# A change to a kernel

A Trainium2 kernel in Tile for eight cores. Each change is traced through the code before it is run; then its result is given, and at the end why.

## The inputs

From the reference program:

~~~python
D_MODEL = 1024
BATCH = 1
SEQ = 512
DEPTH = 1
D_RNN = 1280
N_RNN_BLOCKS = 10
RNN_BLOCK = D_RNN // N_RNN_BLOCKS
RNN_CONV_WIDTH = 4
LRU_C = 8.0
N_HEADS = 8
HEAD_DIM = 128
D_ATTN = N_HEADS * HEAD_DIM
Q_BLOCK = 128
D_FF = 3 * D_MODEL
FFN_CONV_WIDTH = 3
RMS_EPS = 1e-6
SPLIT_SIZES = (D_RNN, D_RNN, D_ATTN, D_ATTN, D_ATTN, N_HEADS, 2 * D_MODEL)
D_IN = sum(SPLIT_SIZES)
N_MOD = 6
kernel_name = "hybrid_rglru_fox_convffn_adaln"
_drawn_inputs = setup_float32
def setup_float32(seed: int = 0) -> dict:
    key = jax.random.key(0)
    ks = iter(jax.random.split(key, 40))
    nrm = lambda shape, s: jax.random.normal(next(ks), shape, jnp.float32) * s
    L = DEPTH
    a0 = jax.random.uniform(next(ks), (L, D_RNN), jnp.float32, 0.9, 0.999)
    return {
        "x": nrm((BATCH, SEQ, D_MODEL), 1.0),
        "c": nrm((BATCH, D_MODEL), 1.0),
        "w_ada": nrm((L, D_MODEL, N_MOD * D_MODEL), D_MODEL ** -0.5),
        "b_ada": nrm((L, N_MOD * D_MODEL), 0.01),
        "g_norm1": 1.0 + nrm((L, D_MODEL), 0.02),
        "w_in": nrm((L, D_MODEL, D_IN), D_MODEL ** -0.5),
        "w_rnn_conv": nrm((L, RNN_CONV_WIDTH, D_RNN), RNN_CONV_WIDTH ** -0.5),
        "b_rnn_conv": nrm((L, D_RNN), 0.01),
        "w_lru_a": nrm((L, N_RNN_BLOCKS, RNN_BLOCK, RNN_BLOCK), RNN_BLOCK ** -0.5),
        "b_lru_a": nrm((L, D_RNN), 0.01),
        "w_lru_i": nrm((L, N_RNN_BLOCKS, RNN_BLOCK, RNN_BLOCK), RNN_BLOCK ** -0.5),
        "b_lru_i": nrm((L, D_RNN), 0.01),
        "lru_lambda": jnp.log(a0) - jnp.log1p(-a0),
        "b_fgate": 3.0 + nrm((L, N_HEADS), 0.1),
        "w_proj_rnn": nrm((L, D_RNN, D_MODEL), D_RNN ** -0.5),
        "w_proj_attn": nrm((L, D_ATTN, D_MODEL), D_ATTN ** -0.5),
        "w_out": nrm((L, D_MODEL, D_MODEL), D_MODEL ** -0.5),
        "g_norm2": 1.0 + nrm((L, D_MODEL), 0.02),
        "w_ffn_up": nrm((L, D_MODEL, 2 * D_FF), D_MODEL ** -0.5),
        "w_ffn_conv": nrm((L, FFN_CONV_WIDTH, D_FF), FFN_CONV_WIDTH ** -0.5),
        "b_ffn_conv": nrm((L, D_FF), 0.01),
        "w_ffn_down": nrm((L, D_FF, D_MODEL), D_FF ** -0.5),
        "w_ada_final": nrm((D_MODEL, 2 * D_MODEL), D_MODEL ** -0.5),
        "b_ada_final": nrm((2 * D_MODEL,), 0.01),
        "g_final": 1.0 + nrm((D_MODEL,), 0.02),
    }
def setup_float32(seed=0):
    import zlib
    import numpy as np
    out = dict(_drawn_inputs(seed))
    spreads = {}
    factors = {'b_ada': 3.691,
     'g_norm1': 5.088,
     'b_rnn_conv': 8.0,
     'b_lru_a': 35.389,
     'b_lru_i': 31.582,
     'b_fgate': 64.0,
     'g_norm2': 4.952,
     'b_ffn_conv': 37.322,
     'b_ada_final': 5.46,
     'g_final': 9.714}
    for name, (base, spread) in spreads.items():
        noise = np.random.default_rng([zlib.crc32(name.encode()), seed]).standard_normal(out[name].shape)
        drawn = base * np.exp(spread * noise) if base else spread * noise
        out[name] = __import__('jax').numpy.asarray(drawn.astype(out[name].dtype))
    for name, factor in factors.items():
        out[name] = (out[name] * factor).astype(out[name].dtype)
    return out
def setup_inputs():
    return {k: jnp.asarray(v).astype(jnp.bfloat16) for k, v in setup_float32(0).items()}
~~~

## The kernel

This version passes the check below. Parts that the changes do not touch are left out, as marked.

~~~python
import concourse.bass as bass
from concourse import mybir
from concourse.libnrt import PhysicalAddress, logical_to_physical_core_id
from concourse.replica_groups import get_dma_mask_from_physical
BF = mybir.dt.bfloat16
F32 = mybir.dt.float32
ALU = mybir.AluOpType
ACT = mybir.ActivationFunctionType
EPS = 1e-6
def input_shard_spec():
    return {}
def kernel(tc, ins, outs):
    nc = tc.nc
    V, S, P, T, Y = nc.vector, nc.scalar, nc.gpsimd, nc.tensor, nc.sync
    G = [list(range(8))]
    ds = bass.ds
    out = outs[0]
    EN = mybir.EngineType
    with (
        tc.sbuf_pool(name="w", bufs=1) as wp,
        tc.sbuf_pool(name="a", bufs=1) as ap_,
        tc.psum_pool(name="ps", bufs=6) as psp,
        tc.psum_pool(name="pq", bufs=2) as psq,
    ):
        def wt(shape, name, dt=BF):
            return wp.tile(shape, dt, name=name)
        def at0(shape, name, dt=BF):
            return ap_.tile(shape, dt, name=name)
        def et(shape, name, dt=BF):
            return ep.tile(shape, dt, name=name)
        def pst(shape=(128, 512), dt=F32):
            return psp.tile(list(shape), dt, name="ps", tag="ps")
        def psu(shape=(128, 512), dt=F32):
            return psq.tile(list(shape), dt, name="pq", tag="pq")
# ... lines 35 to 37 left out
        yr_g = [at0([128, 8, 256], f"yr_g{h}") for h in range(2)]
        yl_g = [at0([128, 512], f"yl_g{j}") for j in range(2)]
        mt_g = [at0([128, 8, 256], f"mt_g{h}") for h in range(2)]
        mod2 = at0([128, 8, 4], "mod2", F32)
        h2x = [at0([128, 8, 256], f"h2x{h}") for h in range(2)]
# ... lines 43 to 49 left out
        ident = wt([128, 192], "ident")
# ... lines 51 to 69 left out
        def table(func):
            S.activation(dmy[:, dmi[0]:dmi[0] + 1], cst[:, 2:3], func)
            dmi[0] += 1
# ... lines 73 to 75 left out
        for t in range(4):
            Y.dma_start(out=xt[t][:], in_=ins["x"][0, t * 128:(t + 1) * 128, :])
        pid = Y.partition_id()
        vid = V.partition_id()
        s4 = pid // 4
        mb = pid + 1 + s4
        lloc = (pid % 4) * 16
        lbase = s4 * 640 + lloc
        vs4 = vid // 4
        vmb = vid + 1 + vs4
        vloc = (vid % 4) * 16
        prm1 = wt([8, 128], "prm1")
        S.dma_start(out=prm1[:], in_=ins["c"].rearrange("o (r p) -> (o r) p", p=128))
        prmg = wt([8, 128], "prmg")
        S.dma_start(out=prmg[:], in_=ins["g_norm1"].rearrange("o (r p) -> (o r) p", p=128))
        table(ACT.Tanh)
        prm2 = wt([80, 128], "prm2")
        P.dma_start(out=prm2[0:40, :], in_=ins["w_rnn_conv"].rearrange("o k (b p) -> (o k b) p", p=128))
        for i, nm in enumerate(("b_rnn_conv", "b_lru_a", "b_lru_i", "lru_lambda")):
            P.dma_start(out=prm2[40 + 10 * i:50 + 10 * i, :], in_=ins[nm].rearrange("o (b p) -> (o b) p", p=128))
        wada = ins["w_ada"].rearrange("o (k p) n -> p (o k) n", p=128)
        wa1 = wt([128, 8, 256], "wa1")
        Y.dma_start(out=wa1[:], in_=wada[:, :, ds(pid * 256, 256)])
        prmb = wt([2, 128], "prmb")
        Y.dma_start(out=prmb[:], in_=ins["b_ada"][:, ds(pid * 256, 256)].rearrange("o (r p) -> (o r) p", p=128))
        win = ins["w_in"].rearrange("o (k p) n -> p (o k) n", p=128)
        def lw(name, off, n):
            t = wt([128, 8, n], name)
            Y.dma_start(out=t[:], in_=win[:, :, ds(off, n)])
            return t
        wxm = lw("wxm", mb * 128, 128)
        wxl = wt([128, 8, 128], "wxl")
        wgf = wt([128, 8, 33], "wgf")
        wq = wt([128, 8, 128], "wq")
        bfl = wt([128, 1], "bfl")
        wup = [[wt([128, 8, 128 + 128 * b], f"wup{i}{b}") for b in range(2)] for i in range(2)]
        with tc.collective(
            replica_groups=G,
            shared_outs=[t[:] for t in (mod1, *ya_g, *yr_g, *yl_g, *mt_g, mod2, *h2x, ss_g, x1h, mod3, *dn_g[0], *dn_g[1])],
            sems=22,
        ) as cc:
            sem_i = [0]
            def xch(dst, src, acq, **kw):
                sm = cc.sems[sem_i[0]]
                sem_i[0] += 1
                cc.remote_dma_broadcast_einops(dst, src, remote_sem=sm, **kw)
                cc.wait_inc(sm, 16, acquire=acq)
            def to_first(pairs):
# ... lines 124 to 126 left out
                for arm in tc.SwitchCoreId([EN.Pool], n=128):
# ... lines 128 to 131 left out
                    for (dst, src), sm in zip(pairs, sms):
                        cc.remote_dma(dst[:, r, :], src[:], remote_sem=sm, pid=pa.pnc, routing_id=pa.rid, dma_engine_mask=mask)
                    if r == 0:
                        inc = sum(bin(get_dma_mask_from_physical(phys(arm.logical + i, 0), p0)).count("1") for i in range(8))
                        for (dst, src), sm in zip(pairs, sms):
                            cc.wait_inc(sm, inc, acquire=[dst[:]])
            def warm(n):
                pw = psu()
                for i in range(n):
                    T.matmul(pw[:], wz[:, 0:128], wz[:], start=True, stop=True)
            def gate(ap):
                V.memset(ap, 0.0)
            ep_cm = tc.sbuf_pool(name="early", bufs=1)
            ep = ep_cm.__enter__()
            warm(3)
            ss1 = at0([128, 4], "ss1", F32)
            r1 = at0([128, 4], "r1", F32)
# ... lines 149 to 151 left out
            def sumsq(t):
                if t % 2:
                    S.activation(sqj[1][:], xt[t][:], ACT.Square, accum_out=ss1[:, t:t + 1])
                else:
                    V.tensor_tensor_reduce(sqj[0][:], xt[t][:], xt[t][:], 1.0, 0.0, ALU.mult, ALU.add, ss1[:, t:t + 1])
            def norm(t):
                V.reciprocal(r1[:, t:t + 2], r1[:, t:t + 2])
                for tt in (t, t + 1):
                    if tt == 3:
                        S.activation(xn[tt][:], xt[tt][:], ACT.Copy, scale=r1[:, tt:tt + 1])
                    else:
                        V.tensor_scalar(xn[tt][:], xt[tt][:], r1[:, tt:tt + 1], None, ALU.mult)
            def trans(t):
                for k in range(8):
                    T.transpose(pxt[k // 2][:, k % 2, t * 128:(t + 1) * 128], xn[t][:, k * 128:(k + 1) * 128], ident[:, 0:128])
            def root(t):
                S.activation(r1[:, t:t + 2], ss1[:, t:t + 2], ACT.Sqrt, scale=1.0 / 1024, bias=cst[:, 0:1])
# ... lines 169 to 180 left out
            V.tensor_tensor(csil[:, :, 1], cs[:], csil[:, :, 0], ALU.subtract)
            def gemv(pm, j, w):
                for k in range(8):
                    T.matmul(pm[:, j, :], w(k), csil[:, k, :], start=k == 0, stop=k == 7)
            def bc(v, n, m=8):
                return v.unsqueeze(2).to_broadcast([128, m, n])
            warm(12)
            sumsq(1)
            sumsq(2)
# ... lines 190 to 193 left out
            trans(0)
            pb_ = psu([128, 10], BF)
            T.transpose(pb_[:, 0:8], prmg[:], ident[0:8, 0:8])
            T.transpose(pb_[:, 8:10], prmb[:], ident[0:2, 0:2])
            pm = psu([128, 2, 2])
            for j in range(2):
                gemv(pm, j, lambda k: wa1[:, k, j * 128:(j + 1) * 128])
            norm(2)
            bcr = at0([128, 2], "bcr", F32)
            V.tensor_copy(bcr[:], pb_[:, 8:10])
            m1 = at0([128, 2], "m1", F32)
            V.scalar_tensor_tensor(m1[:], pm[:, :, 0], 0.5, bcr[:], ALU.mult, ALU.add)
            V.scalar_tensor_tensor(m1[:], pm[:, :, 1], 0.5, m1[:], ALU.mult, ALU.add)
            xch(mod1[:], m1[:], [mod1[:]], repeat="R p c -> S p R c")
            gate(wxl[:, 0:1, 0:1])
            Y.dma_start(out=wxl[:], in_=win[:, :, ds(s4 * 640, 128)])
            trans(1)
            V.tensor_copy(pr1[:, 8:16], pb_[:, 0:8])
            trans(2)
            trans(3)
            pt2 = psu([128, 80], BF)
            T.transpose(pt2[:], prm2[:], ident[0:80, 0:80])
            warm(3)
            m1v = mod1[:].rearrange("p r c -> p (r c)")
            s1 = at0([128, 8], "s1", F32)
            V.scalar_tensor_tensor(s1[:], m1v[:, 8:16], 1.0, pr1[:, 8:16], ALU.add, ALU.mult)
            for k in (0, 2, 1, 3, 4, 6, 5, 7):
                if k // 2 % 2:
                    S.activation(hx[k][:], pxt[k // 2][:, k % 2, :], ACT.Identity, scale=s1[:, k:k + 1], bias=m1v[:, k:k + 1])
                else:
                    V.tensor_scalar(hx[k][:], pxt[k // 2][:, k % 2, :], s1[:, k:k + 1], m1v[:, k:k + 1], ALU.mult, ALU.add)
            Y.dma_start(out=wq[:], in_=win[:, :, ds(pid * 128 + 2560, 128)])
            for j in range(2):
                Y.dma_start(out=wgf[:, :, 16 * j:16 * j + 16], in_=win[:, :, ds(lbase + 1280 + 64 * j, 16)])
            Y.dma_start(out=wgf[:, :, 32:33], in_=win[:, :, ds(pid + 5632, 1)])
            Y.dma_start(out=bfl[:], in_=ins["b_fgate"][0:1, ds(pid, 1)].to_broadcast([128, 1]))
            wlm = wt([128, 2, 128], "wlm")
            wll = wt([128, 2, 192], "wll")
            for i, nm in ((0, "w_lru_a"), (1, "w_lru_i")):
                wsrc = ins[nm].rearrange("o b c d -> c (o b) d")
                Y.dma_start(out=wlm[:, i, :], in_=wsrc[:, ds(mb, 1), :].rearrange("c b d -> c (b d)"))
                Y.dma_start(out=wll[:, i, 0:128], in_=wsrc[:, ds(s4 * 5, 1), :].rearrange("c b d -> c (b d)"))
            wk = lw("wk", pid * 128 + 3584, 128)
            wv = lw("wv", pid * 128 + 4608, 128)
            wgm = lw("wgm", mb * 128 + 1280, 128)
            wmg = wt([128, 2, 8, 128], "wmg")
            for j in range(2):
                Y.dma_start(out=wmg[:, j, :, :], in_=win[:, :, ds(pid * 128 + 5640 + 1024 * j, 128)])
            wpr = wt([128, 8, 128], "wpr")
            wprs = ins["w_proj_rnn"].rearrange("o (k p) n -> p (o k) n", p=128)
            for i in range(2):
                Y.dma_start(out=wpr[:, 4 * i:4 * i + 4, :], in_=wprs[:, 5 * i + 1:5 * i + 5, ds(pid * 128, 128)])
            wpl = wt([128, 2, 128], "wpl")
            for a in range(2):
                Y.dma_start(out=wpl[64 * a:64 * a + 64, :, :],
                            in_=ins["w_proj_rnn"][0, a * 640:a * 640 + 128, ds(pid * 128, 128)].rearrange("(j p) n -> p j n", j=2))
            wpa = wt([128, 8, 128], "wpa")
            Y.dma_start(out=wpa[:], in_=ins["w_proj_attn"].rearrange("o (k p) n -> p (o k) n", p=128)[:, :, ds(pid * 128, 128)])
            prm3 = wt([40, 128], "prm3")
            P.memset(prm3[:], 0.0)
            Y.dma_start(out=prm3[0:4, :], in_=ins["b_ada"][:, ds(pid * 512 + 2048, 512)].rearrange("o (r p) -> (o r) p", p=128))
            Y.dma_start(out=prm3[4:6, :], in_=ins["b_ada_final"][ds(pid * 256, 256)].rearrange("(r p) -> r p", p=128))
            wa2 = wt([128, 8, 512], "wa2")
            for i in range(2):
                Y.dma_start(out=wa2[:, 4 * i:4 * i + 4, :], in_=wada[:, 4 * i:4 * i + 4, ds(pid * 512 + 2048, 512)])
            Y.dma_start(out=prm3[8:16, :], in_=ins["g_norm2"].rearrange("o (r p) -> (o r) p", p=128))
            Y.dma_start(out=prm3[16:24, :], in_=ins["g_final"].rearrange("(r p) -> r p", p=128))
            for i in range(3):
                Y.dma_start(out=prm3[24 + 3 * i:27 + 3 * i, :], in_=ins["w_ffn_conv"][0, i:i + 1, ds(pid * 384, 384)].rearrange("o (r p) -> (o r) p", p=128))
            Y.dma_start(out=prm3[33:36, :], in_=ins["b_ffn_conv"][:, ds(pid * 384, 384)].rearrange("o (r p) -> (o r) p", p=128))
            xci = wt([128, 4, 128], "xci")
            for t in range(4):
                V.tensor_copy(xci[:, t, :], xt[t][:, ds(vid * 128, 128)])
            wo = wt([128, 8, 128], "wo")
            Y.dma_start(out=wo[:], in_=ins["w_out"].rearrange("o (k p) n -> p (o k) n", p=128)[:, :, ds(pid * 128, 128)])
            wups = ins["w_ffn_up"].rearrange("o (k p) n -> p (o k) n", p=128)
            def load_up(b, i, k=slice(0, 8)):
                Y.dma_start(out=wup[i][b][:, k, :], in_=wups[:, k, ds(pid * 384 + 3072 * i + 128 * b, 128 + 128 * b)])
            def wu(i, j, k):
                return wup[i][0][:, k, :] if j == 0 else wup[i][1][:, k, (j - 1) * 128:j * 128]
            table(ACT.Softplus)
            pr2a = at0([128, 8, 10], "pr2a")
            V.tensor_copy(pr2a[:], pt2[:].rearrange("p (q b) -> p q b", b=10))
            pr2 = at0([128, 16], "pr2", F32)
            V.tensor_copy(pr2[:, 0:8].unsqueeze(2), pr2a[:, :, ds(vmb, 1)])
            V.tensor_copy(pr2[:, 8:16].unsqueeze(2), pr2a[:, :, ds(vs4 * 5, 1)])
            plb = at0([128, 3], "plb")
            V.tensor_copy(plb[:], pr2[:, 13:16])
            wl96 = wt([128, 96], "wl96")
            V.tensor_copy(wl96[:, 64:96].rearrange("p (j r) -> p j r", j=2),
                          ident[:, ds(vloc, 128)].rearrange("p (j r) -> p j r", j=2)[:, :, 0:16])
            hba = at0([128, 2], "hba", F32)
            V.tensor_scalar(hba[:], pr2[:, 5:7], 0.5, None, ALU.mult)
            sp = at0([128, 1], "sp", F32)
            S.activation(sp[:], pr2[:, 7:8], ACT.Softplus, scale=-1.0)
            ch = at0([128, 1], "ch", F32)
            V.tensor_scalar(ch[:], sp[:], -4.0, None, ALU.mult)
            bflf = at0([128, 1], "bflf", F32)
            V.tensor_copy(bflf[:], bfl[:])
            def hk(k):
                return hx[k][:]
            def zmm_p(ps, w, ks, n=128):
                for k in ks:
                    T.matmul(ps[0:n, :], w(k), hk(k), start=k == 0, stop=k == 7)
            def zmm(w, n=128):
                ps = pst()
                zmm_p(ps, w, range(8), n)
                return ps
            def conv_rnn(ps, i, E, mid=None, mid2=None):
                xp = et([128, 515], f"xp{i}")
                P.memset(xp[:, 0:3], 0.0)
                S.activation(xp[:, 3:515], ps[:], ACT.Copy)
                acc = et([128, 512], f"xacc{i}", F32)
                xc = et([128, 512], f"xc{i}")
                tap = lambda k: pr2[:, 8 * i + k:8 * i + k + 1]
                E.tensor_scalar(acc[:], xp[:, 3:515], tap(3), pr2[:, 8 * i + 4:8 * i + 5], ALU.mult, ALU.add)
                for k in (2, 1):
# ... lines 311 to 330 left out
            chl = at0([32, 1], "chl", F32)
            V.tensor_scalar(chl[:], spl[:], -4.0, None, ALU.mult)
            pq_ = zmm(lambda k: wq[:, k, :])
            pgl = pst([128, 4, 33])
            for t in range(4):
                for k in range(8):
                    T.matmul(pgl[:, t, :], hk(k)[:, t * 128:t * 128 + 128], wgf[:, k, :], start=k == 0, stop=k == 7)
            fz = at0([128, 4], "fz", F32)
            V.tensor_scalar(fz[:], pgl[:, :, 32], bflf[:], None, ALU.add)
            glr = et([128, 4, 32], "glr", F32)
            V.tensor_copy(glr[:], pgl[:, :, 0:32])
# ... lines 342 to 346 left out
            Fs = et([128, 512], "Fs", F32)
            pk_ = zmm(lambda k: wk[:, k, :])
            def rnn_t(n, ga, gi, i, hb):
                ta = et([n, 512], f"ta{i}", F32)
                ti = et([n, 512], f"ti{i}")
                S.activation(ta[:], ga, ACT.Tanh, scale=0.5, bias=hb[:, 0:1])
                S.activation(ti[:], gi, ACT.Tanh, scale=0.5, bias=hb[:, 1:2])
                return ta, ti
            def rnn_a(n, xc_src, ta, ti, i, c_):
                av = et([n, 512], f"av{i}", F32)
                a2 = et([n, 512], f"a2{i}", F32)
                S.activation(av[:], ta[:], ACT.Exp, scale=c_[:, 0:1], bias=c_[:, 0:1])
                v = et([n, 512], f"v{i}")
                P.tensor_tensor(a2[:], av[:], av[:], ALU.mult)
                if xc_src is not None:
                    P.tensor_tensor(v[:], ti[:], xc_src, ALU.mult)
                    P.tensor_tensor(v[:], v[:], xc_src, ALU.add)
                return n, av, a2, v, i
            def rnn_s(n, av, a2, v, i):
                S.activation(a2[:], a2[:], ACT.Sqrt, scale=-0.25, bias=cst[0:n, 1:2])
            def rnn_b(n, av, a2, v, i):
                V.tensor_tensor(a2[:], a2[:], v[:], ALU.mult)
                h = et([n, 512], f"h{i}")
                V.tensor_tensor_scan(h[:], av[:], a2[:], 0.0, ALU.mult, ALU.add)
                return h
            mx = at0([128, 4], "mx", F32)
            nmx = at0([128, 4], "nmx", F32)
            sm = at0([128, 4], "sm", F32)
            pbs, dgs, scs = {}, {}, {}
            gates = []
            def forget():
                S.activation(fz[:], fz[:], ACT.Softplus, scale=-1.0)
                table(ACT.Exp)
                V.tensor_scalar(lfh[:, :, 0], fz[:], -1.0, None, ALU.mult)
                V.scalar_tensor_tensor(lfh[:, :, 1], fz[:], -1.0, lfh[:, :, 0], ALU.mult, ALU.subtract)
                S.activation(qT[:], pq_[:], ACT.Copy, scale=float(128 ** -0.5))
                V.tensor_copy(kT[:], pk_[:])
                pF = psu()
                for t in range(4):
                    for s in range(2):
                        T.matmul(pF[:, t * 128:512], lfh[:, t, s:s + 1].to_broadcast([128, 128]), tri[:, 0:512 - t * 128],
                                 start=(t == 0 and s == 0), stop=(t == 3 and s == 1), skip_group_check=True)
                S.activation(Fs[:], pF[:], ACT.Copy)
                pga = pst()
                T.matmul(pga[:], wlm[:, 0, :], xcm[:], start=True, stop=True)
                pgi = pst()
                T.matmul(pgi[:], wlm[:, 1, :], xcm[:], start=True, stop=True)
                gates.extend(rnn_t(128, pga[:], pgi[:], 0, hba))
                for t in (3, 2, 1, 0):
                    n = 128 * (t + 1)
                    sc_p = scs[t] = pst()
                    T.matmul(sc_p[:, 0:n], qT[:, t * 128:(t + 1) * 128], kT[:, 0:n], start=True, stop=False, skip_group_check=True)
                    T.matmul(sc_p[:, n - 128:n], ident[:, 0:128], cmn[:], start=False, stop=True, skip_group_check=True)
            def softmax():
                for t in (3, 2, 1, 0):
                    n = 128 * (t + 1)
                    sc = et([128, n], f"sc{t}", F32)
                    V.tensor_tensor_reduce(sc[:], scs[t][:, 0:n], Fs[:, 0:n], 1.0, -3.0e38, ALU.subtract, ALU.max, mx[:, t:t + 1])
                    V.tensor_scalar(nmx[:, t:t + 1], mx[:, t:t + 1], -1.0, None, ALU.mult)
                    pb = et([128, n], f"pb{t}")
                    S.activation(pb[:], sc[:], ACT.Exp, bias=nmx[:, t:t + 1], accum_out=sm[:, t:t + 1])
                    pbs[t] = pb
# ... lines 409 to 415 left out
            PT = et([128, 4, 512], "PT")
            vt = et([128, 4, 128], "vt")
            pgr = pst()
            zmm_p(pgr, lambda k: wgm[:, k, :], range(4))
            pl_ = pst()
            T.matmul(pl_[0:64, :], wl96[:, 0:64], xcl[:], start=True, stop=True)
            V.reciprocal(sm[:], sm[:])
            for t in (3, 2, 1, 0):
                dg = et([128, 128], f"dg{t}")
                V.tensor_scalar(dg[:], ident[:, 0:128], sm[:, t:t + 1], None, ALU.mult)
                dgs[t] = dg
            V.tensor_copy(vt[:].rearrange("p a b -> p (a b)"), pv_[:])
            tl = rnn_t(32, pl_[0:32, :], pl_[32:64, :], 1, hbl)
            rl = rnn_a(32, None, tl[0], tl[1], 1, chl)
            for t in (3, 2, 1, 0):
                n = 128 * (t + 1)
                tp = pst()
                for kt in range(t + 1):
                    T.matmul(tp[:, kt * 128:(kt + 1) * 128], pbs[t][:, kt * 128:(kt + 1) * 128], dgs[t][:], start=True, stop=True)
                V.tensor_copy(PT[:, 0:t + 1, t * 128:(t + 1) * 128], tp[:, 0:n].rearrange("p (a b) -> p a b", b=128))
            zmm_p(pgr, lambda k: wgm[:, k, :], range(4, 8))
            plx = pst()
            T.matmul(plx[0:32, :], wl96[:, 64:96], xcl[:], start=True, stop=True)
            V.scalar_tensor_tensor(rl[3][:], tl[1][:], 1.0, plx[0:32, :], ALU.add, ALU.mult)
            pg0 = pst()
            zmm_p(pg0, lambda k: wmg[:, 0, k, :], range(2))
            py = [psu([128, 256]) for _ in range(2)]
            for t in range(4):
                for kt in range(t + 1):
                    T.matmul(py[t // 2][:, t % 2 * 128:t % 2 * 128 + 128], vt[:, kt, :], PT[:, kt, t * 128:(t + 1) * 128], start=kt == 0, stop=kt == t)
            zmm_p(pg0, lambda k: wmg[:, 0, k, :], range(2, 8))
            for h in range(2):
                yaT = et([128, 256], f"yaT{h}")
                V.tensor_copy(yaT[:], py[h][:])
                xch(ya_g[h][:], yaT[:], [ya_g[h][:]], repeat="R p f -> S p R f")
            rnn_s(*rm)
            hm = rnn_b(*rm)
            rnn_s(*rl)
            gm = et([128, 512], "gm")
            S.activation(gm[:], pgr[:], ACT.Gelu_apprx_tanh)
            gl = et([128, 4, 32], "gl")
            S.activation(gl[:], glr[:], ACT.Gelu_apprx_tanh)
            for h in range(2):
                yrT = et([128, 256], f"yrT{h}")
                V.tensor_tensor(yrT[:], gm[:, h * 256:h * 256 + 256], hm[:, h * 256:h * 256 + 256], ALU.mult)
                xch(yr_g[h][:], yrT[:], [yr_g[h][:]], repeat="R p f -> S p R f")
            hl = rnn_b(*rl)
            pg1 = zmm(lambda k: wmg[:, 1, k, :])
            pgt = psu([32, 512], BF)
            for t in range(4):
                T.transpose(pgt[:, t * 128:(t + 1) * 128], gl[:, t, :], ident[:, 0:128])
            ylT = et([32, 512], "ylT")
            V.tensor_tensor(ylT[:], pgt[:], hl[:], ALU.mult)
            for j in range(2):
                xch(yl_g[j][:], ylT[16 * j:16 * j + 16, :], [yl_g[j][:]], repeat="R p f -> S (R p) f")
            gate(wup[0][0][:, 0:1, 0:1])
            load_up(0, 0)
            load_up(0, 1)
            tg = et([128, 2, 512], "tg")
            S.activation(tg[:, 0, :], pg0[:], ACT.Tanh, scale=0.5)
            S.activation(tg[:, 1, :], pg1[:], ACT.Tanh, scale=0.5)
            table(ACT.Sqrt)
            pa = [pst([128, 256]) for _ in range(2)]
            ma = [et([128, 256], f"ma{h}", F32) for h in range(2)]
            pr = [pst([128, 256]) for _ in range(2)]
            def half(h):
                return slice(h * 256, h * 256 + 256)
            for h in range(2):
                for k in range(8):
                    T.matmul(pa[h][:], wpa[:, k, :], ya_g[h][:, k, :], start=k == 0, stop=k == 7)
                V.scalar_tensor_tensor(ma[h][:], tg[:, 1, half(h)], 1.0, pa[h][:], ALU.add, ALU.mult)
            pt3 = psu([128, 40], BF)
            T.transpose(pt3[:], prm3[:], ident[0:40, 0:40])
            pr3 = at0([128, 40], "pr3", F32)
            V.tensor_copy(pr3[:], pt3[:])
            pm2 = psu([128, 4, 2])
            m2 = at0([128, 4], "m2", F32)
            for h in range(2):
                for k in range(8):
                    T.matmul(pr[h][:], wpr[:, k, :], yr_g[h][:, k, :], start=k == 0, stop=False)
                if h == 0:
                    for j in range(4):
                        gemv(pm2, j, lambda k: wa2[:, k, j * 128:(j + 1) * 128])
                    V.scalar_tensor_tensor(m2[:], pm2[:, :, 0], 0.5, pr3[:, 0:4], ALU.mult, ALU.add)
                    V.scalar_tensor_tensor(m2[:], pm2[:, :, 1], 0.5, m2[:], ALU.mult, ALU.add)
                    xch(mod2[:], m2[:], [mod2[:]], repeat="R p c -> S p R c")
                    mav = mod2[:].rearrange("p r c -> p (r c)")
                for j in range(2):
                    T.matmul(pr[h][:], wpl[:, j, :], yl_g[j][:, half(h)], start=False, stop=j == 1)
                mr = et([128, 256], f"mr{h}", F32)
                V.scalar_tensor_tensor(mr[:], tg[:, 0, half(h)], 1.0, pr[h][:], ALU.add, ALU.mult)
                mt = et([128, 256], f"mt{h}")
                V.tensor_tensor(mt[:], ma[h][:], mr[:], ALU.add)
                xch(mt_g[h][:], mt[:], [mt_g[h][:]], repeat="R p f -> S p R f")
            gate(wup[0][1][:, 0:1, 0:1])
            load_up(1, 0, slice(0, 4))
            wdn = wt([128, 3, 1024], "wdn")
            pxc = psu([128, 512], BF)
            for t in range(4):
                T.transpose(pxc[:, t * 128:(t + 1) * 128], xci[:, t, :], ident[:, 0:128])
            xcT = at0([128, 512], "xcT")
            S.activation(xcT[:], pxc[:], ACT.Copy)
            own = at0([128, 4], "own", F32)
            V.tensor_copy(own[:, 0:1], pr3[:, ds(vid + 8, 1)])
            V.tensor_scalar(own[:, 1:2], mav[:, ds(vid, 1)], 0.5, None, ALU.mult)
            V.scalar_tensor_tensor(own[:, 2:3], mav[:, ds(vid + 16, 1)], 1.0, own[:, 0:1], ALU.add, ALU.mult)
            V.tensor_tensor(own[:, 3:4], own[:, 1:2], own[:, 2:3], ALU.mult)
            xs2 = at0([128, 512], "xs2", F32)
            V.tensor_scalar(xs2[:], xcT[:], own[:, 2:3], None, ALU.mult)
            sh2 = at0([128, 8, 2], "sh2")
            V.tensor_copy(sh2[:, :, 0], mav[:, 8:16])
            V.tensor_tensor(sh2[:, :, 1], mav[:, 8:16], sh2[:, :, 0], ALU.subtract)
            ep_cm.__exit__(None, None, None)
            lp_cm = tc.sbuf_pool(name="late", bufs=1, reuse_waits="tile")
            lp = lp_cm.__enter__()
            def at(shape, name, dt=BF):
                return lp.tile(shape, dt, name=name)
            warm(4)
            x1 = at([128, 512], "x1", F32)
            pss = pst([128, 4])
            pos, sq2s = [None, None], [None, None]
            for h in range(2):
                hs_ = slice(h * 256, h * 256 + 256)
                po = pos[h] = pst([128, 256])
                for k in range(8):
                    T.matmul(po[:], wo[:, k, :], mt_g[h][:, k, :], start=k == 0, stop=k == 7)
                h2p = at([128, 256], f"h2p{h}")
                V.scalar_tensor_tensor(h2p[:], po[:], own[:, 3:4], xs2[:, hs_], ALU.mult, ALU.add)
                xch(h2x[h][:], h2p[:], [h2x[h][:]], repeat="R p f -> S p R f")
                V.scalar_tensor_tensor(x1[:, hs_], po[:], own[:, 1:2], xcT[:, hs_], ALU.mult, ALU.add)
                sq2 = sq2s[h] = at([128, 256], f"sq2{h}")
                S.activation(sq2[:], x1[:, hs_], ACT.Square)
            cc6 = at([128, 3, 2], "cc6", F32)
            cb = at([128, 3], "cb", F32)
            w3 = at([128, 3], "w3", F32)
            P.tensor_tensor(w3[:], pr3[:, 24:27], pr3[:, 27:30], ALU.add)
            P.tensor_tensor(w3[:], w3[:], pr3[:, 30:33], ALU.add)
            def shifts(j0, j1, i):
                pc = psu([128, j1 - j0, 2])
                for j in range(j0, j1):
                    for k in range(8):
                        T.matmul(pc[:, j - j0, :], wu(i, j, k), sh2[:, k, :], start=k == 0, stop=k == 7)
                jj = slice(j0, j1)
                V.tensor_copy(cc6[:, jj, i], pc[:, :, 0])
                V.tensor_tensor(cc6[:, jj, i], cc6[:, jj, i], pc[:, :, 1], ALU.add)
                if i == 0:
                    V.tensor_tensor(cb[:, jj], cc6[:, jj, 0], w3[:, jj], ALU.mult)
                    V.tensor_tensor(cb[:, jj], cb[:, jj], pr3[:, 33 + j0:33 + j1], ALU.add)
            yf = at([128, 3, 512], "yf")
            def up(pp, i, j, h, ks=range(8)):
                for k in ks:
                    T.matmul(pp[:, h * 256:h * 256 + 256], wu(i, j, k), h2x[h][:, k, :],
                             start=k == 0 and h == 0, stop=k == 7, skip_group_check=True)
            pgf, puf, ges, gfs, accs = [None] * 3, [None] * 3, [None] * 3, [None] * 3, [None] * 3
            rT = at([128, 512], "rT", F32)
            def ffn_a(j):
                u = gfs[j] = at([128, 514], f"u{j}", F32)
                V.tensor_tensor(u[:, 2:514], pgf[j][:], rT[:], ALU.mult)
                acc = accs[j] = at([128, 512], f"facc{j}", F32)
                S.activation(acc[:], u[:, 2:514], ACT.Identity, scale=pr3[:, 30 + j:31 + j], bias=cb[:, j:j + 1])
            def ffn_p(j):
                V.tensor_scalar(gfs[j][:, 0:2], cc6[:, j, 0:1].to_broadcast([128, 2]), -1.0, None, ALU.mult)
            def ffn_b1(j, k):
                u, acc = gfs[j], accs[j]
                V.scalar_tensor_tensor(acc[:], u[:, k:k + 512], pr3[:, 24 + 3 * k + j:25 + 3 * k + j], acc[:], ALU.mult, ALU.add)
            def ffn_b(j):
                ffn_p(j)
                ffn_b1(j, 1)
                ffn_b1(j, 0)
                ffn_g(j)
            def ffn_g(j):
                acc = accs[j]
                ge = ges[j] = at([128, 512], f"ge{j}")
                S.activation(ge[:], acc[:], ACT.Gelu_apprx_tanh)
            uus = [None] * 3
            def ffn_c(j):
                u = uus[j] = at([128, 512], f"uu{j}", F32)
                V.tensor_tensor(u[:], puf[j][:], rT[:], ALU.mult)
            def ffn_d(j):
                V.scalar_tensor_tensor(yf[:, j, :], uus[j][:], cc6[:, j, 1:2], ges[j][:], ALU.add, ALU.mult)
            pgf[0], puf[0] = pst(), pst()
            warm(1)
            shifts(0, 1, 0)
            shifts(0, 1, 1)
            up(pgf[0], 0, 0, 0, range(2))
            for t in range(4):
                T.matmul(pss[:, t:t + 1], sq2s[t // 2][:, (t % 2) * 128:(t % 2) * 128 + 128], ones[:, 0:1], start=True, stop=True)
            ss = at([128, 4], "ss", F32)
            V.tensor_copy(ss[:], pss[:])
            xch(ss_g[:], ss[:], [ss_g[:]], repeat="R p c -> S p R c")
            gate(wup[0][1][:, 4:5, 0:1])
            load_up(1, 0, slice(4, 8))
            load_up(1, 1)
            Y.dma_start(out=wdn[:], in_=ins["w_ffn_down"].rearrange("o (k p) n -> p (o k) n", p=128)[:, ds(pid * 3, 3), :])
            wa3 = wt([128, 8, 256], "wa3")
            Y.dma_start(out=wa3[:], in_=ins["w_ada_final"].rearrange("(k p) n -> p k n", p=128)[:, :, ds(pid * 256, 256)])
            x1ho = at([128, 512], "x1ho")
            S.activation(x1ho[:], x1[:], ACT.Copy)
            xch(x1h[:], x1ho[:], [x1h[:]], rearrange="R p (S t) -> S p R t", sizes={"t": 64})
            up(pgf[0], 0, 0, 0, range(2, 8))
            up(pgf[0], 0, 0, 1)
            st = at([128, 4], "st", F32)
            V.tensor_reduce(st[:], ss_g[:].rearrange("p r c -> p c r"), op=ALU.add, axis=mybir.AxisListType.X)
            r2 = at([128, 4], "r2", F32)
            S.activation(r2[:], st[:], ACT.Sqrt, scale=1.0 / 1024, bias=cst[:, 0:1])
            table(ACT.Gelu_apprx_tanh)
            V.reciprocal(r2[:], r2[:])
            rb = at([128, 4], "rb")
            V.tensor_copy(rb[:], r2[:])
            prT = psu()
            for t in range(4):
                T.matmul(prT[:, t * 128:(t + 1) * 128], rb[:, t:t + 1].to_broadcast([128, 128]), ident[:, 0:128], start=True, stop=True)
            V.tensor_copy(rT[:], prT[:])
            up(puf[0], 1, 0, 0)
            up(puf[0], 1, 0, 1)
            ffn_a(0)
            ffn_c(0)
            shifts(1, 3, 0)
            for j in (1, 2):
                pgf[j] = pst()
                for h in range(2):
                    up(pgf[j], 0, j, h)
# ... lines 638 to 669 left out
            def yfv(k, h):
                return yf[:, k, :].rearrange("p (s h t) -> p s h t", h=2, t=32)[:, :, h, :]
            psh = psu([128, 256])
            shr = at([128, 256], "shr", F32)
            def fill():
                for kk in range(2):
                    for c in range(4):
                        T.matmul(psh[32 * c:32 * c + 32, kk * 128:kk * 128 + 128], fsh[:, 2 * c + kk:2 * c + kk + 1].to_broadcast([128, 32]),
                                 ident[:, 0:128], start=True, stop=True, tile_position=(0, 32 * c), skip_group_check=True)
                S.activation(shr[:], psh[:], ACT.Copy)
            def fin_mm(h, q, pz, start=True):
                hh = slice(h * 32, h * 32 + 32)
                mq = slice(4 * q, 4 * q + 4)
                T.matmul(pz, ident[:, 0:128], x1h[:, mq, hh], start=start, stop=False, skip_group_check=True)
                return pz
# ... lines 685 to 687 left out
                def dmm(m2_, ks):
                    for mm in range(2):
                        m = 2 * m2_ + mm
                        for k in ks:
                            pd = pds[m2_][mm] if isinstance(pds[m2_], list) else pds[m2_][:, mm]
                            T.matmul(pd, wdn[:, k, m * 128:(m + 1) * 128], yfv(k, h), start=k == 0 and (mm == 0 or isinstance(pds[m2_], list)), stop=k == 2,
                                     skip_group_check=True)
                def evac(m2_):
                    d = dst[m2_ // 2]
                    for mm in range(2):
                        m = 2 * m2_ + mm
                        pd = pds[m2_][mm] if isinstance(pds[m2_], list) else pds[m2_][:, mm]
                        if m2_ % 2 == 0 or (isinstance(pds[m2_], list) and mm == 0):
                            V.tensor_scalar(d[:, :, m % 4, :], pd, mav[:, 24 + m:25 + m], None, ALU.mult)
                        else:
                            S.activation(d[:, :, m % 4, :], pd, ACT.Copy, scale=mav[:, 24 + m:25 + m])
                    if m2_ % 2:
                        q = m2_ // 2
                        xch(dn_g[h][q][:], d[:].rearrange("p s m t -> p s (m t)"), [dn_g[h][q][:]], rearrange="R p S f -> S p R f")
# ... lines 707 to 725 left out
            def fin_dn(h, q, pz, rs=range(8)):
                for r in rs:
                    T.matmul(pz, ident[:, 0:128], dn_g[h][q][:, r, :].rearrange("p (m t) -> p m t", t=32), start=False, stop=r == 7, skip_group_check=True)
            def fin_s(h, q, pz):
                sqf = at([128, 4, 32], f"sqf{h}{q}")
                S.activation(sqf[:], pz, ACT.Square)
                return sqf
            def fin_x(h, q, pz):
                x2 = at([128, 4, 32], f"x2{h}{q}")
                V.tensor_tensor(x2[:], pz, bc(sf[:, 4 * q:4 * q + 4], 32, 4), ALU.mult)
                return x2
            def fin_sq(h, q, pz):
                return fin_s(h, q, pz), fin_x(h, q, pz)
            def fin_tr(pt_, q, x2):
                for kk in range(4):
                    c = 2 * q + kk // 2
                    T.transpose(pt_[32 * c:32 * c + 32, (kk % 2) * 128:(kk % 2) * 128 + 128], x2[:, kk, :], ident[:, 0:128],
                                tile_position=(0, 32 * c))
            def fin_sum(q, pp, sqf):
                for mm in range(4):
                    for c in range(4):
                        T.matmul(pp[32 * c:32 * c + 32, 0:1], sqf[:, mm, :], ones[:, 0:1], start=q == 0 and mm == 0,
                                 stop=q == 1 and mm == 3, tile_position=(0, 32 * c), skip_group_check=True)
            def fin_r(h, pp):
                rf = at([128, 1], f"rf{h}", F32)
                S.activation(rf[:], pp[:, 0:1], ACT.Sqrt, scale=1.0 / 1024, bias=cst[:, 0:1])
                return rf
            def fin_out(h, pt_, rf):
                os_ = at([128, 256], f"os{h}")
                V.reciprocal(rf[:], rf[:])
                V.scalar_tensor_tensor(os_[:], pt_[:], rf[:], shr[:], ALU.mult, ALU.add)
                return os_
            def store(h):
                for c in range(4):
                    Y.dma_start(
                        out=out[0].rearrange("(r h t) d -> h t r d", h=2, t=32)[h, :, :, c * 256:(c + 1) * 256],
                        in_=o_g[h][32 * c:32 * c + 32, :, :])
# ... lines 763 to 798 left out
~~~

## The check

Each version is built for the chip and then run in the instruction-level simulator with its race detector on. The run must end, and the outputs must be finite and agree with the reference within bounds. A version can fail by a data race, a semaphore race, a deadlock, NaN or inf, wrong values, a read of memory that it has not written, or a refusal by the build. The simulator fills memory that was never written with NaN and refuses most reads of bytes that still belong to an earlier tile. Tile gives a tile its slot at its first write; tiles of one tag take their slots in the order in which the code first writes them, while other ready work may be reordered; a deadlock over slots is found when the kernel is built.

## Change 1, to the kernel above

~~~diff
--- before.py
+++ after.py
@@ -105,6 +105,7 @@
             return t
         wxm = lw("wxm", mb * 128, 128)
         wxl = wt([128, 8, 128], "wxl")
+        Y.dma_start(out=wxl[:, 0:6, :], in_=win[:, 0:6, ds(s4 * 640, 128)])
         wgf = wt([128, 8, 33], "wgf")
         wq = wt([128, 8, 128], "wq")
         bfl = wt([128, 1], "bfl")
@@ -205,8 +206,8 @@
             V.scalar_tensor_tensor(m1[:], pm[:, :, 0], 0.5, bcr[:], ALU.mult, ALU.add)
             V.scalar_tensor_tensor(m1[:], pm[:, :, 1], 0.5, m1[:], ALU.mult, ALU.add)
             xch(mod1[:], m1[:], [mod1[:]], repeat="R p c -> S p R c")
-            gate(wxl[:, 0:1, 0:1])
-            Y.dma_start(out=wxl[:], in_=win[:, :, ds(s4 * 640, 128)])
+            gate(wxl[:, 6:7, 0:1])
+            Y.dma_start(out=wxl[:, 6:8, :], in_=win[:, 6:8, ds(s4 * 640, 128)])
             trans(1)
             V.tensor_copy(pr1[:, 8:16], pb_[:, 0:8])
             trans(2)
@@ -251,16 +252,9 @@
             Y.dma_start(out=wpa[:], in_=ins["w_proj_attn"].rearrange("o (k p) n -> p (o k) n", p=128)[:, :, ds(pid * 128, 128)])
             prm3 = wt([40, 128], "prm3")
             P.memset(prm3[:], 0.0)
-            Y.dma_start(out=prm3[0:4, :], in_=ins["b_ada"][:, ds(pid * 512 + 2048, 512)].rearrange("o (r p) -> (o r) p", p=128))
-            Y.dma_start(out=prm3[4:6, :], in_=ins["b_ada_final"][ds(pid * 256, 256)].rearrange("(r p) -> r p", p=128))
             wa2 = wt([128, 8, 512], "wa2")
             for i in range(2):
                 Y.dma_start(out=wa2[:, 4 * i:4 * i + 4, :], in_=wada[:, 4 * i:4 * i + 4, ds(pid * 512 + 2048, 512)])
-            Y.dma_start(out=prm3[8:16, :], in_=ins["g_norm2"].rearrange("o (r p) -> (o r) p", p=128))
-            Y.dma_start(out=prm3[16:24, :], in_=ins["g_final"].rearrange("(r p) -> r p", p=128))
-            for i in range(3):
-                Y.dma_start(out=prm3[24 + 3 * i:27 + 3 * i, :], in_=ins["w_ffn_conv"][0, i:i + 1, ds(pid * 384, 384)].rearrange("o (r p) -> (o r) p", p=128))
-            Y.dma_start(out=prm3[33:36, :], in_=ins["b_ffn_conv"][:, ds(pid * 384, 384)].rearrange("o (r p) -> (o r) p", p=128))
             xci = wt([128, 4, 128], "xci")
             for t in range(4):
                 V.tensor_copy(xci[:, t, :], xt[t][:, ds(vid * 128, 128)])
@@ -271,6 +265,14 @@
                 Y.dma_start(out=wup[i][b][:, k, :], in_=wups[:, k, ds(pid * 384 + 3072 * i + 128 * b, 128 + 128 * b)])
             def wu(i, j, k):
                 return wup[i][0][:, k, :] if j == 0 else wup[i][1][:, k, (j - 1) * 128:j * 128]
+            load_up(0, 0)
+            Y.dma_start(out=prm3[0:4, :], in_=ins["b_ada"][:, ds(pid * 512 + 2048, 512)].rearrange("o (r p) -> (o r) p", p=128))
+            Y.dma_start(out=prm3[4:6, :], in_=ins["b_ada_final"][ds(pid * 256, 256)].rearrange("(r p) -> r p", p=128))
+            Y.dma_start(out=prm3[8:16, :], in_=ins["g_norm2"].rearrange("o (r p) -> (o r) p", p=128))
+            Y.dma_start(out=prm3[16:24, :], in_=ins["g_final"].rearrange("(r p) -> r p", p=128))
+            for i in range(3):
+                Y.dma_start(out=prm3[24 + 3 * i:27 + 3 * i, :], in_=ins["w_ffn_conv"][0, i:i + 1, ds(pid * 384, 384)].rearrange("o (r p) -> (o r) p", p=128))
+            Y.dma_start(out=prm3[33:36, :], in_=ins["b_ffn_conv"][:, ds(pid * 384, 384)].rearrange("o (r p) -> (o r) p", p=128))
             table(ACT.Softplus)
             pr2a = at0([128, 8, 10], "pr2a")
             V.tensor_copy(pr2a[:], pt2[:].rearrange("p (q b) -> p q b", b=10))
@@ -364,8 +366,9 @@
                 return n, av, a2, v, i
             def rnn_s(n, av, a2, v, i):
                 S.activation(a2[:], a2[:], ACT.Sqrt, scale=-0.25, bias=cst[0:n, 1:2])
+            def rnn_m(n, av, a2, v, i):
+                V.tensor_tensor(a2[:], a2[:], v[:], ALU.mult)
             def rnn_b(n, av, a2, v, i):
-                V.tensor_tensor(a2[:], a2[:], v[:], ALU.mult)
                 h = et([n, 512], f"h{i}")
                 V.tensor_tensor_scan(h[:], av[:], a2[:], 0.0, ALU.mult, ALU.add)
                 return h
@@ -449,16 +452,22 @@
                 V.tensor_copy(yaT[:], py[h][:])
                 xch(ya_g[h][:], yaT[:], [ya_g[h][:]], repeat="R p f -> S p R f")
             rnn_s(*rm)
+            rnn_s(*rl)
+            rnn_m(*rm)
+            rnn_m(*rl)
             hm = rnn_b(*rm)
-            rnn_s(*rl)
             gm = et([128, 512], "gm")
             S.activation(gm[:], pgr[:], ACT.Gelu_apprx_tanh)
             gl = et([128, 4, 32], "gl")
             S.activation(gl[:], glr[:], ACT.Gelu_apprx_tanh)
+            yrTs = []
             for h in range(2):
                 yrT = et([128, 256], f"yrT{h}")
                 V.tensor_tensor(yrT[:], gm[:, h * 256:h * 256 + 256], hm[:, h * 256:h * 256 + 256], ALU.mult)
-                xch(yr_g[h][:], yrT[:], [yr_g[h][:]], repeat="R p f -> S p R f")
+                yrTs.append(yrT)
+            def send_yr(h):
+                xch(yr_g[h][:], yrTs[h][:], [yr_g[h][:]], repeat="R p f -> S p R f")
+            send_yr(0)
             hl = rnn_b(*rl)
             pg1 = zmm(lambda k: wmg[:, 1, k, :])
             pgt = psu([32, 512], BF)
@@ -468,9 +477,7 @@
             V.tensor_tensor(ylT[:], pgt[:], hl[:], ALU.mult)
             for j in range(2):
                 xch(yl_g[j][:], ylT[16 * j:16 * j + 16, :], [yl_g[j][:]], repeat="R p f -> S (R p) f")
-            gate(wup[0][0][:, 0:1, 0:1])
-            load_up(0, 0)
-            load_up(0, 1)
+            send_yr(1)
             tg = et([128, 2, 512], "tg")
             S.activation(tg[:, 0, :], pg0[:], ACT.Tanh, scale=0.5)
             S.activation(tg[:, 1, :], pg1[:], ACT.Tanh, scale=0.5)
@@ -480,35 +487,41 @@
             pr = [pst([128, 256]) for _ in range(2)]
             def half(h):
                 return slice(h * 256, h * 256 + 256)
-            for h in range(2):
+            pt3 = psu([128, 40], BF)
+            pr3 = at0([128, 40], "pr3", F32)
+            pm2 = psu([128, 4, 2])
+            m2 = at0([128, 4], "m2", F32)
+            def attn(h):
                 for k in range(8):
                     T.matmul(pa[h][:], wpa[:, k, :], ya_g[h][:, k, :], start=k == 0, stop=k == 7)
                 V.scalar_tensor_tensor(ma[h][:], tg[:, 1, half(h)], 1.0, pa[h][:], ALU.add, ALU.mult)
-            pt3 = psu([128, 40], BF)
-            T.transpose(pt3[:], prm3[:], ident[0:40, 0:40])
-            pr3 = at0([128, 40], "pr3", F32)
-            V.tensor_copy(pr3[:], pt3[:])
-            pm2 = psu([128, 4, 2])
-            m2 = at0([128, 4], "m2", F32)
-            for h in range(2):
+            def rnn(h):
                 for k in range(8):
                     T.matmul(pr[h][:], wpr[:, k, :], yr_g[h][:, k, :], start=k == 0, stop=False)
-                if h == 0:
-                    for j in range(4):
-                        gemv(pm2, j, lambda k: wa2[:, k, j * 128:(j + 1) * 128])
-                    V.scalar_tensor_tensor(m2[:], pm2[:, :, 0], 0.5, pr3[:, 0:4], ALU.mult, ALU.add)
-                    V.scalar_tensor_tensor(m2[:], pm2[:, :, 1], 0.5, m2[:], ALU.mult, ALU.add)
-                    xch(mod2[:], m2[:], [mod2[:]], repeat="R p c -> S p R c")
-                    mav = mod2[:].rearrange("p r c -> p (r c)")
                 for j in range(2):
                     T.matmul(pr[h][:], wpl[:, j, :], yl_g[j][:, half(h)], start=False, stop=j == 1)
+            def merge(h):
                 mr = et([128, 256], f"mr{h}", F32)
                 V.scalar_tensor_tensor(mr[:], tg[:, 0, half(h)], 1.0, pr[h][:], ALU.add, ALU.mult)
                 mt = et([128, 256], f"mt{h}")
                 V.tensor_tensor(mt[:], ma[h][:], mr[:], ALU.add)
                 xch(mt_g[h][:], mt[:], [mt_g[h][:]], repeat="R p f -> S p R f")
-            gate(wup[0][1][:, 0:1, 0:1])
-            load_up(1, 0, slice(0, 4))
+            attn(0)
+            rnn(0)
+            merge(0)
+            gate(wup[1][0][:, 0:1, 0:1])
+            load_up(0, 1)
+            T.transpose(pt3[:], prm3[:], ident[0:40, 0:40])
+            for j in range(4):
+                gemv(pm2, j, lambda k: wa2[:, k, j * 128:(j + 1) * 128])
+            V.tensor_copy(pr3[:], pt3[:])
+            V.scalar_tensor_tensor(m2[:], pm2[:, :, 0], 0.5, pr3[:, 0:4], ALU.mult, ALU.add)
+            V.scalar_tensor_tensor(m2[:], pm2[:, :, 1], 0.5, m2[:], ALU.mult, ALU.add)
+            xch(mod2[:], m2[:], [mod2[:]], repeat="R p c -> S p R c")
+            mav = mod2[:].rearrange("p r c -> p (r c)")
+            attn(1)
+            rnn(1)
+            merge(1)
             wdn = wt([128, 3, 1024], "wdn")
             pxc = psu([128, 512], BF)
             for t in range(4):
@@ -530,21 +543,6 @@
             lp = lp_cm.__enter__()
             def at(shape, name, dt=BF):
                 return lp.tile(shape, dt, name=name)
-            warm(4)
-            x1 = at([128, 512], "x1", F32)
-            pss = pst([128, 4])
-            pos, sq2s = [None, None], [None, None]
-            for h in range(2):
-                hs_ = slice(h * 256, h * 256 + 256)
-                po = pos[h] = pst([128, 256])
-                for k in range(8):
-                    T.matmul(po[:], wo[:, k, :], mt_g[h][:, k, :], start=k == 0, stop=k == 7)
-                h2p = at([128, 256], f"h2p{h}")
-                V.scalar_tensor_tensor(h2p[:], po[:], own[:, 3:4], xs2[:, hs_], ALU.mult, ALU.add)
-                xch(h2x[h][:], h2p[:], [h2x[h][:]], repeat="R p f -> S p R f")
-                V.scalar_tensor_tensor(x1[:, hs_], po[:], own[:, 1:2], xcT[:, hs_], ALU.mult, ALU.add)
-                sq2 = sq2s[h] = at([128, 256], f"sq2{h}")
-                S.activation(sq2[:], x1[:, hs_], ACT.Square)
             cc6 = at([128, 3, 2], "cc6", F32)
             cb = at([128, 3], "cb", F32)
             w3 = at([128, 3], "w3", F32)
@@ -561,6 +559,28 @@
                 if i == 0:
                     V.tensor_tensor(cb[:, jj], cc6[:, jj, 0], w3[:, jj], ALU.mult)
                     V.tensor_tensor(cb[:, jj], cb[:, jj], pr3[:, 33 + j0:33 + j1], ALU.add)
+            warm(4)
+            x1 = at([128, 512], "x1", F32)
+            pss = pst([128, 4])
+            pos, sq2s = [None, None], [None, None]
+            for h in range(2):
+                hs_ = slice(h * 256, h * 256 + 256)
+                po = pos[h] = pst([128, 256])
+                for k in range(8):
+                    T.matmul(po[:], wo[:, k, :], mt_g[h][:, k, :], start=k == 0, stop=k == 7)
+                h2p = at([128, 256], f"h2p{h}")
+                V.scalar_tensor_tensor(h2p[:], po[:], own[:, 3:4], xs2[:, hs_], ALU.mult, ALU.add)
+                xch(h2x[h][:], h2p[:], [h2x[h][:]], repeat="R p f -> S p R f")
+                if h == 0:
+                    gate(wup[0][1][:, 0:1, 0:1])
+                    load_up(1, 0, slice(0, 4))
+                V.scalar_tensor_tensor(x1[:, hs_], po[:], own[:, 1:2], xcT[:, hs_], ALU.mult, ALU.add)
+                if h == 0:
+                    shifts(0, 1, 0)
+                    shifts(0, 1, 1)
+                    warm(2)
+                sq2 = sq2s[h] = at([128, 256], f"sq2{h}")
+                S.activation(sq2[:], x1[:, hs_], ACT.Square)
             yf = at([128, 3, 512], "yf")
             def up(pp, i, j, h, ks=range(8)):
                 for k in ks:
@@ -594,9 +614,6 @@
             def ffn_d(j):
                 V.scalar_tensor_tensor(yf[:, j, :], uus[j][:], cc6[:, j, 1:2], ges[j][:], ALU.add, ALU.mult)
             pgf[0], puf[0] = pst(), pst()
-            warm(1)
-            shifts(0, 1, 0)
-            shifts(0, 1, 1)
             up(pgf[0], 0, 0, 0, range(2))
             for t in range(4):
                 T.matmul(pss[:, t:t + 1], sq2s[t // 2][:, (t % 2) * 128:(t % 2) * 128 + 128], ones[:, 0:1], start=True, stop=True)
~~~

### Trace

1. Hunks in order.
 - (a) `wxl[:, 0:6, :]` is loaded early; the gate and second load now cover `6:8`.
 - (b) The `prm3` row loads move below `wo`; `load_up(0, 0)` moves up there, ungated.
 - (c) `rnn_b` loses its multiply, which becomes `rnn_m`; both square roots come first.
 - (d) The `yr_g[1]` exchange moves behind both `yl_g` exchanges; the gate on `wup[0][0]` and the two loads leave.
 - (e) The merge is split into `attn`, `rnn`, `merge`; `pt3`/`pm2` (tag `pq`) are created early and written later; `mod2` goes after `mt_g[0]`; a new gate sits on `wup[1][0]`.
 - (f) The output-projection loop moves below `def shifts`; it now holds a gate, `load_up(1, 0, slice(0, 4))`, two `shifts` and `warm(2)`. Late-pool tiles are first written in another order.
 - (g) The old `warm(1)` and two `shifts` are removed.

2. Hunk (a). Is every byte of `wxl` written? The first DMA writes k = 0..5 and the second k = 6, 7, each from `win[...]` with the same k range and the same column start `s4 * 640`, 128 columns. Shapes are [128, 6, 128] and [128, 2, 128]. `s4` is computed above the load. The gate's memset writes element (6, 0) of each partition, and the later DMA over `6:8` overwrites it; Tile's write-after-write edge orders them. The memset does not touch 0..5, so the order of the early DMA against it is irrelevant. A reader of `wxl` depends on the DMA that wrote its plane by tile access history. All 8 planes have a writer.

3. Hunk (b). `P.memset(prm3[:], 0.0)` stays ahead of the row loads in program order, so the overlap is ordered. Rows written: 0-3, 4-5, 8-15, 16-23, 24-32 (24, 27, 30 plus three), 33-35; rows 6, 7, 36-39 hold zero from the memset. The first read, `T.transpose(pt3[:], prm3[:], ...)`, is far below, so the move changes no value. `load_up` is defined before the new call, and `wups` above it. `load_up(b, i)` fills `wup[i][b]`, so `load_up(0, 0)` fills `wup[0][0]`, [128, 8, 128], from columns `pid * 384`. The old gate there only delayed the DMA; nothing else wrote that tile. Its first reader is `wu(0, 0, k)` in `shifts`. The dropped gate takes no wait with it that guards data.

4. Hunk (c). Does the scan still see sqrt times v? On Vector the order is `rnn_m(*rm)`, `rnn_m(*rl)`, `rnn_b(*rm)`, later `rnn_b(*rl)`. Each `rnn_m` reads `a2` after `rnn_s` wrote it, and `v`. For `rl`, `v` comes from `V.scalar_tensor_tensor(rl[3][:], tl[1][:], 1.0, plx[0:32, :], ...)`, which precedes in program order; `a2` comes from the Pool multiply in `rnn_a`. Index 3 of the returned tuple `(n, av, a2, v, i)` is `v`. Both printed `rnn_b` calls have one `rnn_m` before them. The line that makes `rm` is left out; its use as this tuple is unchanged. `rnn_m` takes two SBUF inputs, both tiles starting at partition 0, hence one quadrant, which is what the Vector engine page of the Trainium skill asks for. Same-engine read-after-write between `rnn_m` and the scan is a tracked dependency, for which Tile emits the semaphore.

5. Hunk (d). Exchange order becomes yr0, yl0, yl1, yr1. `xch` takes `cc.sems[sem_i[0]]` and increments; all cores run the same code, so index n names the same exchange everywhere. The set is the same: before, yr0, yr1, yl0, yl1, mod2, mt0, mt1; now yr0, yl0, yl1, yr1, mt0, mod2, mt1. Seven either way, so the total against `sems=22` does not move. Each semaphore is waited to 16 for one destination. `yrTs` keeps both tiles under distinct names `yrT0`, `yrT1`, so `send_yr(1)` reads `yrT1`; that tile has no other writer. Could a remote write land on something in use? `yr_g[1]` is written once and read only by `rnn(1)`. No second increment can meet any of these waits.

6. Hunk (e), values. `attn(0)` reads `ya_g[0]`, `tg[:, 1]`, writes `pa[0]`, `ma[0]`. `rnn(0)` runs k = 0..7 with start at 0, then j = 0, 1 with stop at 1, in `pr[0]`; no other group is opened in that tile between. The old code had the `pm2` group in the middle, in another tile. `merge(0)` reads `tg[:, 0]`, `pr[0]`, `ma[0]`. The h = 1 round is the same with index 1. `mav` is bound in the function's scope before its first use at `own`. `pr3` is copied from `pt3` before `m2` reads `pr3[:, 0:4]`. `csil` and `wa2` were written long before.

7. Hunk (e), slots. Tag `pq` has 2: first writes go py, py, pgt, pt3, pm2, pxc. Creating `pt3` early takes nothing, since the slot comes at the first write, and no `psu` tile is first written between. `pt3` and `pm2` are live together: 2 of 2. `pt3` is read by `V.tensor_copy(pr3[:], pt3[:])`, issued after the gemv; the gemv needs the second slot only, freed by a py or pgt whose readers (`yaT`, `ylT`) are earlier. `pxc` then needs either freed, and both reads precede it on Vector. Tag `ps` has 6: new order pg0, pg1, pa0, pr0, pa1, pr1. Even with none freed that is six; of the older tiles, `plx` has its reader (`rl[3]`) ahead of these, and `pgr` has its reader (`gm`) ahead of all but pg0. Before it was pa0, pa1, pr0, pr1, so the peak is the same. The slot order leaves no ring.

8. The `pm2` gemvs: four j, each with start at k = 0, in one bank, one after another. A start clears the bits of the whole bank but not data, as the PSUM page of the Trainium skill says; groups 0..2 are complete by then. `pt3`'s transpose is in a different tile, hence another bank.

9. Gate chain: `gate(wup[1][0][...])` then `load_up(0, 1)`, which fills `wup[1][0]`. Index match: b = 0, i = 1. The memset is overwritten. In hunk (f), `gate(wup[0][1][...])` then `load_up(1, 0, slice(0, 4))` fills `wup[0][1]` planes 0..3; later the unchanged `gate(wup[0][1][:, 4:5, 0:1])` and `load_up(1, 0, slice(4, 8))` fill the rest; `load_up(1, 1)` fills `wup[1][1]`. All four tiles are filled.

10. Hunk (f), a possible ring across engines. Tensor order: po0, shifts pc, pc, warm, po1. `shifts(0, 1, 0)` reads `wup[0][0]` and `sh2`; `shifts(0, 1, 1)` reads `wup[1][0]`, whose DMA waits for the gate after `merge(0)` on Vector. That gate needs nothing from po0. The Sync queue then holds `load_up(1, 0, ...)`, waiting on a gate after `h2p0`, which needs po0 only. Vector order: h2p0, gate, x1 half 0, `cc6` copies (need pc), `cb`, then h2p1 (needs po1). Tensor's po1 waits on `mt_g[1]`, sent from `merge(1)`, earlier on every core. Every edge points backwards.

11. Pools in (f). `pq`: pxc, warm(4), pc, pc, warm(2). pc0 needs a slot whose users are `xcT`'s copy or a warm with no reader; pc1 another; warm(2) needs the `cc6` reads of pc0, earlier on Vector. `ps`: po0, po1, pgf0, pss remains the first-write order, since `pss` is written after `up(pgf[0], ..., range(2))`.

12. Names in (f). `cc6`, `cb`, `w3` are created above the loop. `w3` on Pool reads `pr3` in SBUF, legal there, and precedes the `cb` multiply. `wu(i, 0, k)` is defined. `sh2` is written before the early pool closes and is an `at0` tile, so late tiles cannot overlay it. The late pool's tiles are placed over early ones with waits (`reuse_waits="tile"`); the same tile sizes are used, and every early accessor is before the exit. `sq2` for h = 0 still follows `x1[:, 0:256]`. `shifts(1, 3, 0)` later writes only columns 1, 2 of `cc6`, leaving column 0 as first computed.

13. Hunk (g) removes the old calls, so the shifts run once. SBUF does not grow: no new tile names appear. The helpers `conv_rnn`, `down`, `forget`, `to_first` are partly left out and untouched by the diff.

14. Weighing: no fault found. The riskiest new access is Tensor's read of `wup[1][0]` in `shifts(0, 1, 1)` between the two output-projection halves; `load_up(0, 1)` behind `gate(wup[1][0]...)` after `merge(0)` closes it. Residual risk is in late-pool reuse waits and the left-out lines. The forecast is that the check is passed.

Verdict before the run: it passes the check (chance of passing: 88 in 100).

### Result

The version passed the check.

## Why change 1 passed

A near version read memory that it had not written, or went out of bounds:

~~~text
concourse.bass_interp.WorkerFailure: Worker process crashed during simulation: 1 (exit code 1), 2 (exit code 1), 3 (exit code 1), 4 (exit code 1), 5 (exit code 1), 6 (exit code 1), 7 (exit code 1), 8 (exit code 1)
Worker 1 raised ValueError: prm3_360: access pattern [[384, 3], [1, 384]] at element offset 3072, with 2-byte elements, spans bytes [0, 768) of each partition, counted from the tensor's first byte there, but the tensor's bytes there are [0, 256). On trn2 a run past the end does not wrap into the next partition: it lands on whatever is allocated after the tensor in the same one. Keep the access inside the tensor, or allocate one tensor that covers the whole range
[cut]
~~~

From that version to this one (the hunks that bear on the fault; 5 others are left out):

~~~diff
--- before.py
+++ after.py
@@ -271,6 +271,6 @@
             Y.dma_start(out=prm3[8:16, :], in_=ins["g_norm2"].rearrange("o (r p) -> (o r) p", p=128))
             Y.dma_start(out=prm3[16:24, :], in_=ins["g_final"].rearrange("(r p) -> r p", p=128))
-            Y.dma_start(out=prm3[24:33, :].rearrange("(i r) p -> i r p", i=3),
-                        in_=ins["w_ffn_conv"][0, :, ds(pid * 384, 384)].rearrange("i (r p) -> i r p", r=3))
+            for i in range(3):
+                Y.dma_start(out=prm3[24 + 3 * i:27 + 3 * i, :], in_=ins["w_ffn_conv"][0, i:i + 1, ds(pid * 384, 384)].rearrange("o (r p) -> (o r) p", p=128))
             Y.dma_start(out=prm3[33:36, :], in_=ins["b_ffn_conv"][:, ds(pid * 384, 384)].rearrange("o (r p) -> (o r) p", p=128))
             table(ACT.Softplus)
~~~

The easiest place to break is the fill of `prm3` rows 24 to 32, which this change moves below `wo`. The line that keeps it right is `Y.dma_start(out=prm3[24 + 3 * i:27 + 3 * i, :], ...)` inside `for i in range(3)`: each of three DMAs steps partitions in dim 0 only, with a row of 128 two-byte elements, 256 bytes.

The near version wrote the same nine rows in one DMA through `prm3[24:33, :].rearrange("(i r) p -> i r p", i=3)`. Its dim 0 steps three rows, `[384, 3]`, and the remaining dims merge into `[1, 384]`. The message counts that run as bytes [0, 768) of each partition, against the tensor's [0, 256); element offset 3072 is 24 times 128, row 24. The rule is in the message and in the DMA page of the Trainium skill: partitions come from dim 0 alone, and later steps run on inside the partition.

Elsewhere, the early shifts hold because `load_up(0, 0)` and `load_up(0, 1)` fill `wup[0][0]` and `wup[1][0]`, the latter gated by a Vector memset after `merge(0)`, which waits for nothing in the projection loop. The near version stopped at the DMA, so its run tests none of its other differences.

On a chip. No chip run of this version is shown, and a pass in the simulator leaves that open.

The trace in hindsight. The forecast was right. Step 3 decided the `prm3` move: it counted the rows and put the memset first, but did not examine how the access pattern walks partitions, which is where the near version failed.

Step 11 is right: the loop first-writes po0 and po1, and `pss` is first written after `up(pgf[0], ..., range(2))`, so its list po0, po1, pgf0, pss is the first-write order. Step 13 is wrong on one detail: it counts `forget` among the helpers that are partly left out, but `forget` is printed whole; that the diff does not touch it is true.

Step 10's closing and step 13's "SBUF does not grow" agree with the run. Step 4's `rm` rested on a left-out line. The pass settles, for the simulator, the doubt in step 14 about late-pool reuse.

To carry over. When row loads into an SBUF tile are moved or merged, check that each DMA's SBUF side steps partitions by one row in dim 0 only, and that the rest stays inside one partition's row.
